# A change to a kernel

A Trainium2 kernel in Tile. Each change is traced through the code before it is run; then its result is given, and at the end why.

## The inputs

From the reference program:

~~~python
D_MODEL = 1024
BATCH = 1
SEQ = 512
DEPTH = 1
PLE_DIM = 256
DN_HEADS = 4
DN_HEAD_DIM = 128
DN_WIDTH = DN_HEADS * DN_HEAD_DIM
CONV_WIDTH = 4
CHUNK = 64
DA_HEADS = 4
DA_HEAD_DIM = 64
DA_V_DIM = 2 * DA_HEAD_DIM
DA_QK_WIDTH = DA_HEADS * 2 * DA_HEAD_DIM
DA_WIDTH = DA_HEADS * DA_V_DIM
Q_BLOCK = 128
N_GROUPS = 4
EXPERTS_PER_GROUP = 4
N_EXPERTS = N_GROUPS * EXPERTS_PER_GROUP
TOP_K_IN_GROUP = 2
EXPERT_FF = 256
IN_SIZES = (3 * DN_WIDTH, DN_WIDTH, DN_HEADS, DN_HEADS, DA_QK_WIDTH, DA_QK_WIDTH, DA_WIDTH, 2 * D_MODEL)
IN_DIM = sum(IN_SIZES)
LN_EPS = 1e-5
RMS_EPS = 1e-6
kernel_name = 'hybrid_deltanet_diffattn_hmoe_deepnorm'
_first_inputs = setup_inputs
_narrow_inputs = setup_inputs
~~~

The reference program's inputs, by name, type and shape:

~~~text
x: float32 [1, 512, 1024]
p: float32 [1, 1, 512, 256]
emb_ln_g: float32 [1024]
emb_ln_b: float32 [1024]
w_in: float32 [1, 1024, 5640]
b_in: float32 [1, 5640]
conv_w: float32 [1, 4, 1536]
dn_a_log: float32 [1, 4]
dn_dt_bias: float32 [1, 4]
dn_norm_w: float32 [1, 128]
w_dn_o: float32 [1, 512, 1024]
da_lq1: float32 [1, 64]
da_lk1: float32 [1, 64]
da_lq2: float32 [1, 64]
da_lk2: float32 [1, 64]
da_subln_w: float32 [1, 128]
w_da_o: float32 [1, 512, 1024]
w_out: float32 [1, 1024, 1024]
ln1_g: float32 [1, 1024]
ln1_b: float32 [1, 1024]
w_router_group: float32 [1, 1024, 4]
b_router_group: float32 [1, 4]
w_router_expert: float32 [1, 1024, 16]
b_router_expert: float32 [1, 16]
w_exp_gate: float32 [1, 16, 1024, 256]
w_exp_up: float32 [1, 16, 1024, 256]
w_exp_down: float32 [1, 16, 256, 1024]
w_ple_gate: float32 [1, 1024, 1024]
b_ple_gate: float32 [1, 1024]
w_ple_proj: float32 [1, 256, 1024]
ln2_g: float32 [1, 1024]
ln2_b: float32 [1, 1024]
~~~

## The kernel

This version passes the check below. Parts that the changes do not touch are left out, as marked.

~~~python
import math
from contextlib import ExitStack, contextmanager
import concourse.bass as bass
import concourse.tile as tile
from concourse import mybir
from concourse._compat import with_exitstack
F32 = mybir.dt.float32
F32R = mybir.dt.float32r
BF16 = mybir.dt.bfloat16
I32 = mybir.dt.int32
AF = mybir.ActivationFunctionType
OP = mybir.AluOpType
AX = mybir.AxisListType
PSUM = bass.MemoryType.PSUM
DRAM = bass.MemoryType.DRAM
S = 512
D = 1024
NT = 4
NE = 16
# ... lines 20 to 25 left out
PW = 504
C_EMBG, C_EMBB, C_BIN, C_CONV, C_DNW, C_SUB = 0, 8, 16, 56, 104, 105
NCOL = 106
R_ALOG, R_DT, R_LQ, R_LK = 0, 4, 8, 136
R_BB, R_BPG = 264, 784
R_EG, R_EB, R_G1, R_B1, R_G2, R_B2 = 1828, 2852, 3876, 4900, 5924, 6948
NROW = 7972
K_ID, K_U, K_ONE, K_CAP, K_M1, K_M2, K_IOTA, K_PID = 0, 128, 256, 384, 512, 576, 640, 768
K_DESC = 773
# ... lines 35 to 48 stand in the diff
def weave(main, side, per):
    n = 0
    live = True
    for _ in main:
        n += 1
        if live and n % per == 0:
            live = next(side, None) is not None
    for _ in side:
        pass
@with_exitstack
def block_kernel(ctx, tc, x, pT, wA, wB, wO, wM, wPG, wPP, wE, wD, cols, rows, consts, out):
    nc = tc.nc
    PE, DVE, ACT, POOL = nc.tensor, nc.vector, nc.scalar, nc.gpsimd
    cp = ctx.enter_context(tc.tile_pool(name="cp", bufs=1))
    bp = ctx.enter_context(tc.tile_pool(name="bp", bufs=NB))
    sp = ctx.enter_context(tc.tile_pool(name="sp", bufs=3))
    mps = ExitStack()
    mp = mps.enter_context(tc.tile_pool(name="mp", bufs=NM))
    pg = ctx.enter_context(tc.tile_pool(name="pg", bufs=3, space=PSUM))
    pt = ctx.enter_context(tc.tile_pool(name="pt", bufs=5, space=PSUM))
    dp = ctx.enter_context(tc.tile_pool(name="dp", bufs=1, space=DRAM))
    n_tiles = [0]
    mids = [mp]
    def nm(base):
        n_tiles[0] += 1
        return f"{base}_{n_tiles[0]}"
    def big(shape, dt=F32, name="big"):
        return bp.tile([128] + list(shape), dt, name=nm(name), tag="B")
    def mid(shape, dt=F32, name="mid"):
        return mids[-1].tile([128] + list(shape), dt, name=nm(name), tag="M")
    def small(w, dt=F32, name="small"):
        return cp.tile([128, w], dt, name=nm(name))
    def tiny(w, name, dt=F32):
        return sp.tile([128, w], dt, name=name, tag="tiny4")
    def bank(name="ps"):
        return pt.tile([128, 512], F32, name=nm(name), tag="T")
    def gbank(name="pg"):
        return pg.tile([128, 512], F32, name=nm(name), tag="G")
    def h4(ap):
        return ap.rearrange("p (h d) -> p h d", h=4)
    def bc(ap2, n):
        return ap2.rearrange("p (h o) -> p h o", o=1).to_broadcast([128, 4, n])
    def row_ap(off, n):
        return bass.AP(tensor=rows.tensor, offset=rows.offset + off, ap=[[0, 128], [1, n]])
    @contextmanager
    def strict(*engines):
# ... lines 95 to 97 left out
        for eng in engines:
            mine = [i for i in traced[n0:] if i.engine == eng.engine]
            for a_, b_ in zip(mine, mine[1:]):
                tc.add_manual_dep(b_, a_.name, mybir.DependencyInfo(mybir.DependencyClass.NoSync, mybir.DependencyReason.DATA),
# ... lines 102 to 116 left out
    warm = mid([512], BF16, name="warm")
    POOL.memset(warm, 0.0)
    wps = gbank("warmps")
    for _ in range(NWARM):
        PE.matmul(wps, warm[:, 0:128], warm, start=True, stop=True)
    cst = cp.tile([128, NKEEP], F32, name="cst")
    emb = big([2, 1024], name="emb")
    xt = [big([2, 1024], name="x") for _ in range(2)]
# ... lines 125 to 129 left out
    er, sel = mid([512], name="er")[:4], mid([512], name="sel")[:4]
    eh, el_, sr = (mid([512], F32R, name="es")[:4] for _ in range(3))
# ... lines 132 to 135 left out
        DVE.tensor_tensor(el_, er, eh.bitcast(F32), op=OP.subtract)
    def spread_emb(i):
        ps = bank("pse")
        sl = slice((i % 2) * 512, (i % 2 + 1) * 512)
        for j, part in enumerate((eh, el_)):
            PE.matmul(ps, sr[:, i * 128:(i + 1) * 128], part, start=j == 0, stop=j == 1)
        if EC[i] == "A":
            ACT.activation(emb[:, i // 2, sl], ps, AF.Copy)
        else:
            DVE.tensor_copy(emb[:, i // 2, sl], ps)
    col = cp.tile([128, NCOL], F32, name="col")
# ... lines 147 to 150 left out
    iota = cst[:, K_IOTA:K_IOTA + 128]
    pid = cst[:, K_PID:K_PID + 4]
    dummy = cst[:, K_PID + 4:K_PID + 5]
    desc = cst[:, K_DESC:K_DESC + 4]
    half = cp.tile([128, 32], F32, name="half")
    POOL.memset(half[:, :16], -0.5)
    POOL.memset(half[:, 16:], 0.5)
    junk = cp.tile([128, 128], F32, name="junk")
    def pool_pow(out_ap, in_ap, n, neg=True):
        e = half[:, 0:n] if neg else half[:, 16:16 + n]
        POOL.tensor_tensor(out_ap, in_ap, e, op=OP.pow)
    stream = [("PP", 0, wPP, [2, 1024])]
    for c in range(2):
        stream.append(("B", c, wB[c], [8, 260]))
    for c in range(12):
        stream.append(("A", c, wA[c], [8, 256]))
    for a in range(2):
        for j in range(2):
            stream.append(("A", 12 + 4 * a + 2 * j, wA[12 + 4 * a + 2 * j], [8, 256]))
            stream.append(("A", 13 + 4 * a + 2 * j, wA[13 + 4 * a + 2 * j], [8, 256]))
            stream.append(("O", (a, j), wO[a, j], [4, 512]))
    for c in range(4):
# ... lines 173 to 186 stand in the diff
    loads = []
    def flat(ap, nd):
        return ap if nd == 2 else ap.rearrange("p a b -> p (a b)")
    def load_to(n):
        while nload[0] < min(n, len(stream)):
            i = nload[0]
            k, _, src, shp = stream[i]
            raw[i] = big(shp, name="w" + k)
            if i:
                nc.sync.dma_start(flat(raw[i], 3), flat(src, 3))
            else:
# ... lines 198 to 204 stand in the diff
    def split_to(n, lo_eng=DVE):
        while nsplit[0] < min(n, 2 * len(stream)):
            i, j = divmod(nsplit[0], 2)
            k, _, _, shp = stream[i]
            load_to(i + 1)
            n2, w = shp[0] // 2, shp[1]
            r = raw[i][:, j * n2:(j + 1) * n2, :]
# ... lines 212 to 215 left out
            if j:
                raw.pop(i)
            nsplit[0] += 1
    def weights(kind, idx, loads=3, splits=2):
        n = where[kind, idx]
        n2 = stream[n][3][0] // 2
        load_to(n + 1 + loads)
        def get(k, sl=slice(None)):
            j, kk = divmod(k, n2)
            split_to(2 * n + j + 1 + splits)
            hl = parts[n, j]
            return hl[:, 0, kk, sl], hl[:, 1, kk, sl]
        return get
    def mm3(ps, n, term):
        for i in range(n):
            (lh, ll), (rh, rl) = term(i)
            PE.matmul(ps, lh, rh, start=i == 0, stop=False)
            PE.matmul(ps, lh, rl, start=False, stop=False)
            PE.matmul(ps, ll, rh, start=False, stop=i == n - 1)
            yield 1
    for ch in "prw01c32":
# ... lines 237 to 239 left out
        elif ch == "c":
            load_c0()
        elif ch == "p":
            nc.sync.dma_start(ptile, pT)
        elif ch == "w":
# ... lines 245 to 252 left out
    bb = [mid([260], name="bb") for _ in range(2)]
    for i in range(2):
        nc.sync.dma_start(bb[i], row_ap(R_BB + 260 * i, 260))
    ppd = dp.tile([S, D], F32, name="ppd")
# ... lines 257 to 261 left out
    def ple_proj():
        w = weights("PP", 0, loads=2, splits=0)
        po = [big([2, 1024], name="PPo") for _ in range(2)]
        for t in range(NT):
            tq = slice(t * 128, (t + 1) * 128)
            for nh in range(2):
                ps = gbank()
                sl = slice(nh * 512, (nh + 1) * 512)
                yield from mm3(ps, 2, lambda k: ((pth[:, k, tq], ptl[:, k, tq]), w(k, sl)))
                ACT.activation(po[t // 2][:, t % 2, sl], ps, AF.Copy, scale=0.5 / ALPHA)
            nc.sync.dma_start(ppd[tq, :], po[t // 2][:, t % 2, :])
    hTh = [big([4, 512], F32R, name="hTh") for _ in range(2)]
    hTl = [big([4, 512], F32R, name="hTl") for _ in range(2)]
    h0d = dp.tile([S, D], F32, name="h0d")
# ... lines 276 to 286 left out
    def affine(ht, mu, r, gb):
        DVE.scalar_tensor_tensor(ht, ht, mu, gb[:, 0, :], op0=OP.subtract, op1=OP.mult)
        DVE.scalar_tensor_tensor(ht, ht, r, gb[:, 1, :], op0=OP.mult, op1=OP.add)
    def norm_rows(ht, r, gb, eps=LN_EPS):
        affine(ht, row_stats(ht, r, eps), r, gb)
    def turn_rows(ht, hh, hl, tq):
        for kk in range(2):
            ps = bank("psh")
            for k in range(4):
                PE.transpose(ps[:, k * 128:(k + 1) * 128], ht[:, (kk * 4 + k) * 128:(kk * 4 + k + 1) * 128], ident)
            ACT.activation(hh[kk][:, :, tq], h4(ps), AF.Copy)
            DVE.tensor_tensor(hl[kk][:, :, tq], h4(ps), hh[kk][:, :, tq].bitcast(F32), op=OP.subtract)
# ... lines 299 to 304 left out
    def turn0(t):
        turn_rows(x_rows(t), hTh, hTl, slice(t * 128, (t + 1) * 128))
# ... lines 307 to 309 left out
    def cut0(t):
        return tuple(v[:, t:t + 1] for v in (nmu0, ss0, rstd0))
    def sums0(t):
        nmu, ss, rs = cut0(t)
        z = mus[t] = big([1024], name="z0")
        ACT.activation(z, x_rows(t), AF.Copy, accum_out=nmu)
        DVE.tensor_scalar(nmu, nmu, -1.0 / D, None, op0=OP.mult)
    def squares0(t):
        nmu, ss, rs = cut0(t)
        ACT.activation(mus[t], x_rows(t), AF.Square, bias=nmu, accum_out=ss)
        DVE.tensor_scalar(ss, ss, 1.0 / D, LN_EPS, op0=OP.mult, op1=OP.add)
        pool_pow(rs, ss, 1)
        DVE.tensor_tensor(nmu, nmu, rs, op=OP.mult)
    def bias0(t):
        nmu, _, rs = cut0(t)
        DVE.scalar_tensor_tensor(nmu, mus[t], -1.0, rs, op0=OP.mult, op1=OP.mult)
    def white0(t):
        nmu, _, rs = cut0(t)
        ACT.activation(x_rows(t), x_rows(t), AF.Identity, bias=nmu, scale=rs)
    def hk(k):
        return hTh[k // 4][:, k % 4, :], hTl[k // 4][:, k % 4, :]
    def cut(pair, tq):
        return pair[0][:, tq], pair[1][:, tq]
    ple = ple_proj()
    def ple_steps(n):
        for _ in range(n):
            next(ple, None)
    VB = big([4, 520], name="VB")
    def vda(c, t):
        w = weights("B", c)
        ps = gbank()
        tq = slice(t * 128, (t + 1) * 128)
        steps(mm3(ps[:, :260], 8, lambda k: (cut(hk(k), tq), w(k))))
        DVE.tensor_tensor(VB[:, t, c * 260:(c + 1) * 260], ps[:, :260], bb[c], op=OP.add)
    def token(k):
        eng = POOL if k[-1] == "P" else DVE
        c, n = k[0], int(k.rstrip("P")[1:] or 0)
        if c == "E":
            split_emb()
        elif c == "e":
            spread_emb(n)
        elif c == "m":
            mus[n] = stats0(n)
        elif c == "p":
            split_p(eng)
        elif c == "s":
            split_to(n, eng)
        elif c == "a":
            affine(x_rows(n), mus[n], rstd0[:, n:n + 1], emb)
        elif c == "l":
            ple_steps(n)
        elif c == "u":
            sums0(n)
        elif c == "q":
            squares0(n)
        elif c == "k":
            bias0(n)
        elif c == "w":
            white0(n)
        elif c in "gb":
            eng.tensor_tensor(x_rows(n), x_rows(n), emb[:, c == "b", :], op=OP.mult if c == "g" else OP.add)
        elif c == "t":
            turn0(n)
        elif c == "v":
            vda(n // 10, n % 10)
    HEAD = "E0 pP s2 e1 m0 e3 e2 e0 l1 l1 u1 l1 l1 l1 a0 l1 q1 l1 m3 l1 t0 w1 l1 l1 a3 l1 g1P s3 b1P s4 l99 t3 v00 t1 m2 v13 v11 a2 v01 l1 v03 t2 v10 v02 v12"
    with strict(PE, DVE, ACT, POOL):
        for k in HEAD.split():
            token(k)
    for t in range(NT):
        keep0(t)
    bw3, dnw, nbq, hb, ndum = (small(n, name="k") for n in (12, 2, 4, 16, 1))
    eal = small(4, name="eal")
    with behind(DVE):
# ... lines 384 to 388 left out
        DVE.tensor_scalar(ndum, dummy, -1.0, None, op0=OP.mult)
    with behind(ACT):
        ACT.activation(eal, rw[:, R_ALOG:R_ALOG + 4], AF.Exp)
    def proj(c, use):
        w = weights("A", c)
        for i in range(2):
            ps = gbank()
            yield from mm3(ps, 8, lambda k: (w(k, slice(i * 128, (i + 1) * 128)), hk(k)))
# ... lines 397 to 399 left out
    def conv_to(dst, b0):
        def use(b, ps):
            pad = mid([515], name="pad")
            POOL.memset(pad[:, 0:3], 0.0)
            w = [col[:, C_CONV + 4 * b + j:C_CONV + 4 * b + j + 1] for j in range(4)]
            ACT.activation(pad[:, 3:515], ps, AF.Identity, bias=bcol(b))
            acc = mid([512], name="acc")
            ACT.activation(acc, ps, AF.Identity, bias=bw3[:, b:b + 1], scale=w[3])
            for j in range(3):
                DVE.scalar_tensor_tensor(acc, pad[:, j:j + 512], w[j], acc, op0=OP.mult, op1=OP.add)
            th = mid([512], name="th")
            ACT.activation(th, acc, AF.Tanh, scale=0.5)
            DVE.scalar_tensor_tensor(dst[:, b - b0, :], th, 1.0, acc, op0=OP.add, op1=OP.mult)
# ... lines 413 to 419 left out
    b2 = cp.tile([128, 4, 4], F32, name="b2")
    ACT.activation(b2, VB[:, :, 256:260], AF.Tanh, scale=0.5)
    DVE.tensor_scalar(b2, b2, 1.0, 0.5, op0=OP.add, op1=OP.mult)
    ax = cp.tile([128, 4, 4], F32, name="ax")
    DVE.tensor_tensor(ax, VB[:, :, 516:520],
                      rw[:, R_DT:R_DT + 4].rearrange("p (o h) -> p o h", o=1).to_broadcast([128, 4, 4]), op=OP.add)
    aa = cp.tile([128, 4, 4], F32, name="aa")
    DVE.scalar_tensor_tensor(aa, ax, -1.0, ax, op0=OP.mult, op1=OP.max)
    ACT.activation(aa, aa, AF.Exp, scale=-1.0)
    DVE.tensor_scalar(aa, aa, 1.0, None, op0=OP.add)
    ACT.activation(aa, aa, AF.Ln)
    gg = cp.tile([128, 4, 4], F32, name="gg")
    DVE.scalar_tensor_tensor(gg, ax, 0.0, aa, op0=OP.max, op1=OP.add)
    DVE.scalar_tensor_tensor(gg, gg, -1.0, eal.rearrange("p (o h) -> p o h", o=1).to_broadcast([128, 4, 4]),
# ... lines 434 to 436 left out
    oeps, ww, nw, sv = (small(16, name="s") for _ in range(4))
    b2f = b2.rearrange("p a b -> p (a b)")
    PT = big([4, 4, 128], name="PT")
    AT = big([4, 4, 128], name="AT")
    X = big([4, 4, 128], name="X")
# ... lines 442 to 445 left out
    PBd = dp.tile([4, 4, 4, 32, 32], F32, name="PBd")
    XBd = dp.tile([4, 4, 4, 32, 32], F32, name="XBd")
    def hcol(a, c, h):
        return a[:, c * 4 + h:c * 4 + h + 1]
    def prep_k():
# ... lines 451 to 472 left out
        DVE.tensor_tensor(ww, rc, b2f, op=OP.mult)
        DVE.tensor_scalar(nw, ww, -1.0, None, op0=OP.mult)
        DVE.tensor_scalar(se, se, 0.25, None, op0=OP.mult)
        pool_pow(sv, se, 16, neg=False)
        yield 1
        for c in range(4):
            tk = slice(c * 128, (c + 1) * 128)
            psr = bank("psr")
            for h in range(4):
                PE.matmul(psr[:, h * 128:(h + 1) * 128], g2[:, c * 4 + h:c * 4 + h + 1].to_broadcast([128, 128]), upper,
                          start=True, stop=True)
            E = AT[:, c]
# ... lines 485 to 526 left out
    def zgate(b, ps):
        zb = mid([512], name="zb")
        ACT.activation(zb, ps, AF.Identity, bias=bcol(b))
        th = mid([512], name="zth")
        ACT.activation(th, zb, AF.Tanh, scale=0.5)
# ... lines 532 to 542 left out
    def inverse():
# ... lines 544 to 552 left out
        for c in range(4):
            tk = slice(c * 128, (c + 1) * 128)
# ... lines 555 to 558 left out
            DVE.transpose(T[:, c].rearrange("p a b -> p (a b)"), X[:, c].rearrange("p a b -> p (a b)"))
# ... lines 560 to 566 left out
        mk = cst[:, K_M1:K_M1 + 64].rearrange("p (o n s) -> p o n s", o=1, n=2).to_broadcast([128, 4, 2, 32])
        Zs = []
        for c in range(4):
# ... lines 570 to 572 left out
            Z = mid([4, 128], name="Z")
            POOL.memset(Z, 0.0)
            DVE.tensor_tensor(ev(Z), q4(pz[:, 0:256]), mk, op=OP.mult)
            Zs.append(Z)
            yield 1
        for c in range(4):
            Z, Xc, Tc = Zs[c], X[:, c], T[:, c]
# ... lines 580 to 587 left out
        for c in range(4):
# ... lines 589 to 591 left out
            Z = mid([4, 64], name="Z2")
            ACT.activation(Z[64:128].rearrange("p h s -> p (h s)"), pz[64:128, 0:256], AF.Copy)
            Zs.append(Z)
            yield 1
        for c in range(4):
            px = bank("px")
            for h in range(4):
                PE.matmul(px[0:64, h * 64:(h + 1) * 64], Zs[c][64:128, h, :], X[64:128, c, h, 64:128], start=True, stop=True)
            ACT.activation(X[0:64, c, :, 64:128], px[0:64, 0:256].rearrange("p (h s) -> p h s", h=4), AF.Copy)
            yield 1
    def scan():
        ST = None
        for c in range(4):
            tk = slice(c * 128, (c + 1) * 128)
            c4 = slice(c * 4, c * 4 + 4)
# ... lines 607 to 609 left out
            vs = mid([4, 128], name="vs")
# ... lines 611 to 622 left out
            for h in range(4):
                PE.matmul(py[:, h * 128:(h + 1) * 128], X[:, c, h, :], vs[:, h, :], start=True, stop=True)
            vt = mid([4, 128], name="vt")
            DVE.tensor_tensor(vt, h4(py), bc(ww[:, c4], 128), op=OP.mult)
            yield 1
            if c < 3:
# ... lines 629 to 631 left out
                SN = mid([4, 128], name="ST")
# ... lines 633 to 638 left out
            if c:
# ... lines 640 to 642 left out
                os_ = mid([4, 128], name="os")
# ... lines 644 to 663 left out
    def split_o(c, po):
        tk = slice(c * 128, (c + 1) * 128)
        oh, ol = OHL[0]
        f = mid([4, 128], name="of")
# ... lines 668 to 684 left out
    ltm = mid([2, 64], name="ltm")
    lqk = mid([256], name="lqk")
# ... lines 687 to 689 left out
    DVE.tensor_reduce(lsum[:, 0:2], ltm, axis=AX.X, op=OP.add)
# ... lines 691 to 698 left out
    LO, HI = slice(0, 64), slice(64, 128)
    def attention():
        OHL[1] = (big([4, 512], F32R, name="AH"), big([4, 512], F32R, name="AL"))
        st = {}
        def prep(h):
            q, k = QA[:, h, :], KA[:, h, :]
            kl = mid([512], F32R, name="kl")
            for m, (own, other) in enumerate(((LO, HI), (HI, LO))):
                qs, ks = mid([512], F32R, name="qs"), mid([512], F32R, name="ks")
# ... lines 708 to 710 left out
                POOL.tensor_copy(ks[other], ks[own])
# ... lines 712 to 715 left out
        def score(i):
            h, qt = divmod(i, 4)
            n = (qt + 1) * 128
            tq = slice(qt * 128, (qt + 1) * 128)
# ... lines 720 to 722 left out
            for m, own in enumerate((LO, HI)):
                qs, ks = st["q", h, m], st["k", h, m]
                ps = bank("psc")
                PE.matmul(ps[:, :n], qs[:, tq], ks[:, :n], start=True, stop=False)
                PE.matmul(ps[:, :n], qs[own, tq], kl[own, :n], start=False, stop=True)
                tt = mid([512], name="tt")
# ... lines 729 to 732 left out
                P01.append(tt)
# ... lines 734 to 737 left out
        def turn(i):
            qt = i % 4
            a = st.pop(("a", i))
# ... lines 741 to 743 left out
            aT = mid([512], name="aT")
            ACT.activation(aT[:, :(qt + 1) * 128], ps[:, :(qt + 1) * 128], AF.Copy)
            st["aT", i] = aT
        def value(i):
# ... lines 748 to 750 left out
            po, aT = st["po", h], st.pop(("aT", i))
# ... lines 752 to 755 left out
            if qt == 3:
# ... lines 757 to 764 left out
                on = mid([4, 128], name="on")
                DVE.tensor_tensor(on, h4(po), bc(r4, 128), op=OP.mult)
                st["on", h] = on
        def finish(h):
            on = st.pop(("on", h))
            ps = bank("pot")
            for t in range(4):
                PE.transpose(ps[:, t * 128:(t + 1) * 128], on[:, t, :], ident)
            oh, ol = OHL[1][0][:, h, :], OHL[1][1][:, h, :]
            f = mid([512], name="of")
            DVE.tensor_scalar(f, ps, dnw[:, 1:2], None, op0=OP.mult)
            ACT.activation(oh, ps, AF.Copy, scale=dnw[:, 1:2])
            DVE.tensor_tensor(ol, f, oh.bitcast(F32), op=OP.subtract)
        prep(0)
        for i in range(19):
# ... lines 780 to 790 left out
            if i >= 6 and (i - 6) % 4 == 0:
                finish((i - 6) // 4)
                yield 1
    M1 = [big([4, 512], name="M1") for _ in range(2)]
    MHL = {}
    def mixing(a):
        for j in range(2):
            ths = []
            def gate(b, ps):
                th = mid([512], name="gth")
                ACT.activation(th, ps, AF.Tanh, bias=hb[:, b - 24:b - 23], scale=0.5)
                ths.append(th)
            for jj in range(2):
                yield from proj(12 + 4 * a + 2 * j + jj, gate)
            w = weights("O", (a, j))
            xh, xl = OHL[a]
            for i in range(4):
                ps = gbank()
                sl = slice(i * 128, (i + 1) * 128)
                yield from mm3(ps, 4, lambda k: (w(k, sl), (xh[:, k, :], xl[:, k, :])))
                m1 = M1[j][:, i, :]
                if a == 0:
                    DVE.scalar_tensor_tensor(m1, ths[i], 1.0, ps, op0=OP.add, op1=OP.mult)
                else:
                    DVE.scalar_tensor_tensor(ths[i], ths[i], 1.0, ps, op0=OP.add, op1=OP.mult)
                    DVE.tensor_tensor(m1, m1, ths[i], op=OP.add)
                    mh, ml = MHL[0][j][:, i, :], MHL[1][j][:, i, :]
                    ACT.activation(mh, m1, AF.Copy)
                    DVE.tensor_tensor(ml, m1, mh.bitcast(F32), op=OP.subtract)
    weave(mixing(0), attention(), 2)
# ... lines 821 to 832 stand in the diff
    h1d = dp.tile([S, D], F32, name="h1d")
    H1H = [big([4, 512], F32R, name="H1H") for _ in range(2)]
    H1L = [big([4, 512], F32R, name="H1L") for _ in range(2)]
    rstd1 = small(4, name="rstd1")
# ... lines 837 to 843 stand in the diff
        tq = slice(t * 128, (t + 1) * 128)
        ps = gbank()
        w = [weights("M", 2 * nh + i, loads=4, splits=3) for i in range(2)]
        steps(mm3(ps, 8, lambda k: (cut(two(MH, ML, k), tq), w[k // 4](k % 4))))
        s1 = h1[t // 2][:, t % 2, nh * 512:(nh + 1) * 512]
        DVE.scalar_tensor_tensor(s1, ps, 0.5 / ALPHA, s1, op0=OP.mult, op1=OP.add)
    def ln1_rows(t):
        tq = slice(t * 128, (t + 1) * 128)
# ... lines 852 to 858 stand in the diff
        n = PGW[c]
        c0 = sum(PGW[:c])
        w = weights("PG", c, loads=PGL)
        tq = slice(t * 128, (t + 1) * 128)
        ps = gbank()
        steps(mm3(ps[:, :n], 8, lambda k: (cut(two(H1H, H1L, k), tq), w(k, slice(0, n)))))
        o = 20 if c == 0 else 0
        if c == 0:
            DVE.tensor_tensor(LG[:, t, :], ps[:, :20], bpg[:, 0:20], op=OP.add)
        return ps, n, o, c0
    def gate_p_use(c, t, ps, n, o, c0):
        xb = mid([262], name="xb")
        d0 = c0 + o - 20
        e0 = d0 - PW * (c // 2)
        pp = PP[c // 2][:, t, e0:e0 + n - o]
# ... lines 874 to 886 stand in the diff
        wout(1, t)
        ln1_rows(t)
        if t >= 1:
            ln1_turn(t - 1)
    RT = {}
    def route():
        def t3(n, name, dt=F32):
            return cp.tile([128, 4, n], dt, name=nm(name))
        def t1(name):
            return cp.tile([128, 4], F32, name=nm(name))
        def b3(a, n):
            return a.rearrange("p (t o) -> p t o", o=1).to_broadcast([128, 4, n])
        descb = desc.rearrange("p (o e) -> p o e", o=1).to_broadcast([128, 4, 4])
        def first_max(src, name):
            m = t1(name + "m")
            DVE.tensor_reduce(m, src, axis=AX.X, op=OP.max)
            q = t3(4, name + "q")
            DVE.tensor_tensor(q, src, b3(m, 4), op=OP.is_equal)
            DVE.tensor_tensor(q, q, descb, op=OP.mult)
# ... lines 906 to 914 stand in the diff
        gs = t1("gs")
        DVE.tensor_reduce(gs, ex, axis=AX.X, op=OP.add)
        DVE.tensor_scalar(gs, gs, 2.0 * ALPHA, None, op0=OP.mult)
        gv = t1("gv")
        DVE.reciprocal(gv, gs)
        pr = cp.tile([128, 4, 4, 4], F32, name="rpr")
        l4 = t3(4, "l4")
        for t in range(4):
# ... lines 923 to 931 stand in the diff
        den = t1("den")
        DVE.tensor_scalar(den, x2, 1.0, None, op0=OP.add)
        DVE.reciprocal(den, den)
        W12 = cp.tile([128, 8], F32, name="W12")
        DVE.tensor_tensor(W12[:, 0:4], gv, den, op=OP.mult)
        DVE.tensor_tensor(W12[:, 4:8], W12[:, 0:4], x2, op=OP.mult)
        R = cp.tile([128, 8, 48], F32, name="Rr")
        mx = cp.tile([128, 4, 16], BF16, name="mx")
        for c, o_ in enumerate((o1, o2)):
            for t in range(4):
                DVE.tensor_tensor(R[:, c * 4 + t, 32:48].rearrange("p (g e) -> p g e", g=4),
                                  og[:, t, :].rearrange("p (g o) -> p g o", o=1).to_broadcast([128, 4, 4]),
                                  o_[:, t, :].rearrange("p (o e) -> p o e", o=1).to_broadcast([128, 4, 4]), op=OP.mult)
        DVE.tensor_tensor(mx, R[:, 0:4, 32:48], R[:, 4:8, 32:48], op=OP.add)
        ob = cp.tile([128, 128], BF16, name="ob")
        ub = cp.tile([128, 128], BF16, name="ub")
# ... lines 948 to 951 left out
        pp = bank("ppos")
        PE.matmul(pp[:, 0:64], ub, mx.rearrange("p a b -> p (a b)"), start=True, stop=False)
        for t in range(3):
            PE.matmul(pp[:, (t + 1) * 16:64], ob, mx[:, t:t + 1, :].to_broadcast([128, 3 - t, 16]), start=False, stop=t == 2)
        pc = bank("pcnt")
        for t in range(4):
            PE.matmul(pc[:, 0:16], ob, mx[:, t, :], start=t == 0, stop=t == 3)
        for c in range(2):
            DVE.tensor_tensor(R[:, c * 4:c * 4 + 4, 0:16], R[:, c * 4:c * 4 + 4, 32:48],
# ... lines 961 to 968 stand in the diff
        DVE.tensor_copy(cn[:, 0:16], pc[:, 0:16])
        DVE.tensor_reduce(cn[:, 16:17], cn[:, 0:16], axis=AX.X, op=OP.max)
        ci = cp.tile([128, 17], I32, name="ci")
        DVE.tensor_copy(ci, cn)
        RT["n"], RT["R"], RT["pos"] = ci, R, pos
        yield 1
        RT["g"], RT["s"], RT["w"] = slots(0)
    def slots(b):
        pos = RT["pos"]
        if b:
            pos = sp.tile([128, 8], F32, name="posb", bufs=1)
            DVE.tensor_scalar(pos, RT["pos"], -128.0 * b, None, op0=OP.add)
        pi = bank("pidx")
        for c in range(8):
# ... lines 983 to 1005 stand in the diff
        for kk in range(2):
            ps = bank("psx")
            for k in range(4):
                PE.transpose(ps[:, k * 128:(k + 1) * 128], xr[:, (kk * 4 + k) * 128:(kk * 4 + k + 1) * 128], ident)
            ks = slice(kk * 4, kk * 4 + 4)
            ACT.activation(xT[:, 0, ks, :], h4(ps), AF.Copy)
            if split:
                DVE.tensor_tensor(xT[:, 1, ks, :], h4(ps), xT[:, 0, ks, :].bitcast(F32), op=OP.subtract)
        return xT
    def up(xT, gu, mmul, th=None):
        ps = gbank("pup")
        steps(mmul(ps, 8, lambda k: ((xT[:, 0, k, :], xT[:, 1, k, :]), gu(k))))
        th = mid([512], name="eth") if th is None else th
        ACT.activation(th[:, :256], ps[:, :256], AF.Tanh, scale=0.5)
        DVE.scalar_tensor_tensor(th[:, :256], th[:, :256], 1.0, ps[:, :256], op0=OP.add, op1=OP.mult)
        DVE.tensor_tensor(th[:, 256:], th[:, :256], ps[:, 256:], op=OP.mult)
        return th
    def turn_h(th, split, hT=None):
        ps = bank("psf")
        for f in range(2):
            PE.transpose(ps[:, f * 128:(f + 1) * 128], th[:, 256 + f * 128:256 + (f + 1) * 128], ident)
        hT = mid([2, 2, 128], F32R if split else F32, name="hT") if hT is None else hT
        p3 = ps[:, :256].rearrange("p (k d) -> p k d", k=2)
        ACT.activation(hT[:, 0], p3, AF.Copy)
        if split:
            DVE.tensor_tensor(hT[:, 1], p3, hT[:, 0].bitcast(F32), op=OP.subtract)
        return hT
    def down(hT, dw, wcol, idxs, mmul, keep=None, y=None):
        y = half_slot("y") if keep is None and y is None else y
        for nh in range(2):
            ps = gbank("pdn")
            sl = slice(nh * 512, (nh + 1) * 512)
            steps(mmul(ps, 2, lambda f: ((hT[:, 0, f, :], hT[:, 1, f, :]), dw(f, sl))))
            if keep is not None:
                ACT.activation(keep[:, 0, sl], ps, AF.Copy, scale=wcol)
                DVE.scalar_tensor_tensor(keep[:, 1, sl], ps, wcol, keep[:, 0, sl].bitcast(F32), op0=OP.mult, op1=OP.subtract)
                continue
# ... lines 1043 to 1050 stand in the diff
        gate_p_use(0, t, *gate_p(0, t))
    ln1_turn(3)
    q = gate_p(1, 0)
    p3 = gate_p(0, 3)
    rt = route()
    next(rt)
    gate_p_use(1, 0, *q)
# ... lines 1058 to 1060 left out
        gate_p_use(1, t, *q[t - 1])
    units = [(1, 3)] + [(c, t) for c in (2, 3) for t in range(NT)]
    def unit():
        if units:
            c, t = units.pop(0)
            gate_p_use(c, t, *gate_p(c, t))
    unit()
# ... lines 1068 to 1095 stand in the diff
            PE.matmul(ps, l, r, start=i == 0, stop=i == n - 1)
            yield 1
    def beyond():
        top = nc.values_load(RT["n"][:1, 16:17], min_val=0, max_val=S)
        with tc.If(top > 128):
            gd = dp.tile([3, 128, 16], I32, name="ovg")
            sd = dp.tile([3, 128, 16], I32, name="ovs")
            wd = dp.tile([3, 128, 16], F32, name="ovw")
            for b in range(1, 4):
                tg, ts_, tw = slots(b)
                nc.sync.dma_start(gd[b - 1], tg)
                nc.sync.dma_start(sd[b - 1], ts_)
                nc.sync.dma_start(wd[b - 1], tw)
# ... lines 1109 to 1115 stand in the diff
                for b in range(1, 4):
                    with tc.If(cnt > 128 * b):
                        nc.sync.dma_start(ig, gd[b - 1, :, bass.ds(e, 1)])
                        nc.sync.dma_start(is_, sd[b - 1, :, bass.ds(e, 1)])
                        nc.sync.dma_start(iw, wd[b - 1, :, bass.ds(e, 1)])
# ... lines 1121 to 1162 stand in the diff
                                  stop=e == LAST[1] and i == 1)
                DVE.tensor_tensor_reduce(r[:, sl], ps, r[:, sl], scale=1.0, scalar=0.0, op0=OP.add, op1=OP.add,
                                         accum_out=rs[:, nh:nh + 1])
            nmu, ss, sd, nb = (sp.tile([128, 1], F32, name=n) for n in ("nmu", "ss", "sd", "nb"))
            DVE.tensor_scalar(nmu, rs[:, 0:1], rs[:, 1:2], -1.0 / D, op0=OP.add, op1=OP.mult)
            z = big([1024], name="z")
            ACT.activation(z, r, AF.Square, bias=nmu, accum_out=ss)
            DVE.tensor_scalar(ss, ss, 1.0 / D, LN_EPS / ALPHA ** 2, op0=OP.mult, op1=OP.add)
            pool_pow(sd, ss, 1)
            DVE.tensor_tensor(nb, nmu, sd, op=OP.mult)
            ACT.activation(z, r, AF.Identity, bias=nb, scale=sd)
            for eng, sl in ((DVE, slice(0, CUT)), (POOL, slice(CUT, D))):
                eng.tensor_tensor(z[:, sl], z[:, sl], ln2[:, 0, sl], op=OP.mult)
                eng.tensor_tensor(z[:, sl], z[:, sl], ln2[:, 1, sl], op=OP.add)
            nc.sync.dma_start(out[t * 128:(t + 1) * 128, :], z)
    finish()
    beyond()
def lay_out(i):
# ... lines 1181 to 1195 left out
    wM = np.stack([kblk(wo[kh * 512:(kh + 1) * 512, nh * 512:(nh + 1) * 512]) for nh in range(2) for kh in range(2)])
# ... lines 1197 to 1199 left out
    for j, n in enumerate(PGW):
# ... lines 1201 to 1205 left out
    wD = a["w_exp_down"][0].reshape(16, 2, 128, 1024).transpose(0, 2, 1, 3)
# ... lines 1207 to 1212 left out
    for n, s in enumerate(bstart):
        cols[:, C_BIN + n] = bi[s:s + 128]
    for n, s in enumerate(cstart):
# ... lines 1216 to 1230 left out
    cst[:, K_CAP:K_CAP + 128] = np.where(p <= j, 0.0, -BIG)
# ... lines 1232 to 1239 left out
    cst[:, K_DIST:K_DIST + 512] = np.where(dist >= 0, dist, BIG)
    arrays = {
        "x": a["x"].reshape(S, D), "pT": a["p"].reshape(S, 256).T.reshape(2, 128, S).transpose(1, 0, 2),
        "wA": wA, "wB": wB, "wO": wO, "wM": wM, "wPG": wPG, "wPP": wPP, "wE": wE, "wD": wD,
        "cols": cols, "rows": rows, "consts": cst}
    return {k: np.ascontiguousarray(v) for k, v in arrays.items()}
_ARGS = ["x", "pT", "wA", "wB", "wO", "wM", "wPG", "wPP", "wE", "wD", "cols", "rows", "consts"]
def kernel(**inputs):
# ... lines 1248 to 1253 left out
    out = nc.dram_tensor("out", (S, D), F32, kind="ExternalOutput").ap()
# ... lines 1255 to 1257 left out
    return r.results[0]["out"].reshape(1, S, D)
~~~

## The check

Each version is built for the chip and then run in the instruction-level simulator with its race detector on. The run must end, and the outputs must be finite and agree with the reference within bounds. A version can fail by a data race, a semaphore race, a deadlock, NaN or inf, wrong values, a read of memory that it has not written, or a refusal by the build. The simulator fills memory that was never written with NaN and refuses most reads of bytes that still belong to an earlier tile. Tile gives a tile its slot at its first write; tiles of one tag take their slots in the order in which the code first writes them, while other ready work may be reordered; a deadlock over slots is found when the kernel is built. The race detector takes semaphore waits and drains, with what follows from them, as order. Queue order serves between TensorE's matmuls and transposes, except in the row-tile case below; on another engine it does not order a compute instruction's write after an earlier compute instruction's read, whatever the distance. It also counts as data races, when nothing orders them, two engines on one PSUM bank and 32-partition quadrant, reads included; two matmuls from different row tiles of one tiling mode into one bank and quadrant; and two Pool instructions in which different Q7 cores both read or both write the same 16 partitions, the cores being counted from each operand's start partition. A wait on an engine's compute instruction covers its earlier compute instructions. Most reads of SBUF or PSUM bytes last written under another tensor's name are refused, padding included.

## Change 1, to the kernel above

~~~diff
--- before.py
+++ after.py
@@ -35,14 +35,16 @@
 K_DIST = 780
 NCST = 780 + 512
 NKEEP = 780
-NB, NM, NM2, NX, NY = 19, 16, 7, 3, 2
+NB, NM, NM2, NX, NY = 19, 16, 5, 2, 2
 UE = 4
-IFE, ALLL = 15, 0
+ORD = tuple(4 * g + i for i in range(4) for g in range(4))
+IFE, IY0 = 15, 13
+FAR = 2048.0
 KEEPR = 0
 PREPAT = 0
 POOLS = []
 DEEP, FIRST = 2, 0
-LOADS, SPLITS, PGL, AHEAD, PRE, LSLOPE, LMIN = 7, 3, 8, 3, 4, 0, 3
+LOADS, LATER, SPLITS, PGL, AHEAD, PRE = 6, 8, 3, 8, 2, 4
 def steps(gen):
     for _ in gen:
         pass
@@ -173,14 +175,14 @@
         stream.append(("M", c, wM[c], [4, 512]))
     for c in range(3):
         stream.append(("PG", c, wPG[c], [8, 262]))
-    for e in range(NE):
+    for n, e in enumerate(ORD):
         stream.append(("E", (e, 0), wE[e, 0], [4, 512]))
         stream.append(("E", (e, 1), wE[e, 1], [4, 512]))
-        if 0 < e:
-            stream.append(("D", e - 1, wD[e - 1], [2, 1024]))
-        if e == UE - 1:
+        if n:
+            stream.append(("D", ORD[n - 1], wD[ORD[n - 1]], [2, 1024]))
+        if n == UE - 1:
             stream.append(("PG", 3, wPG[3], [8, 262]))
-    stream.append(("D", NE - 1, wD[NE - 1], [2, 1024]))
+    stream.append(("D", ORD[-1], wD[ORD[-1]], [2, 1024]))
     where = {(k, i): n for n, (k, i, _, _) in enumerate(stream)}
     raw, parts = {}, {}
     nload, nsplit = [0], [0]
@@ -198,7 +200,7 @@
                 for j in range(2):
                     nc.sync.dma_start(raw[i][:, j], src[:, j])
             loads.append(nc.cur_bb.bb.instructions[-1])
-            if i >= where["E", (FIRST, 0)]:
+            if i >= where["E", (ORD[0], 0)]:
                 tc.add_manual_dep(loads[i], loads[i - DEEP].name,
                                   mybir.DependencyInfo(mybir.DependencyClass.Sync, mybir.DependencyReason.DATA), reason="few loads in flight")
             nload[0] += 1
@@ -821,12 +823,23 @@
     h1 = [big([2, 1024], name="h1") for _ in range(2)]
     for t in range(NT):
         nc.sync.dma_start(h1[t // 2][:, t % 2, :], h0d[t * 128:(t + 1) * 128, :])
+    yd = dp.tile([2 * S, D], F32, name="yd")
+    zero = mid([512], name="zero")
+    POOL.memset(zero, 0.0)
+    def clear_planes(z):
+        for i in range(4):
+            nc.sync.dma_start(yd.rearrange("(p a) (b d) -> p (a b) d", p=128, b=2)[:, i * 4:(i + 1) * 4],
+                              z.rearrange("p (o d) -> p o d", o=1).to_broadcast([128, 4, 512]))
+    clear_planes(zero)
     for k in range(2):
         MHL[k] = [big([4, 512], F32R, name="MHL") for _ in range(2)]
     steps(mixing(1))
     mps.close()
     mids.append(ctx.enter_context(tc.tile_pool(name="mq", bufs=NM2)))
     hp = ctx.enter_context(tc.tile_pool(name="hp", bufs=2))
+    XR = [hp.tile([128, 1024], F32, name=f"xr{i}", tag=f"xr{i}", bufs=1) for i in range(NX)]
+    for xr in XR:
+        POOL.memset(xr, 0.0)
     MH, ML = MHL[0], MHL[1]
     ln1 = big([2, 1024], name="ln1")
     nc.sync.dma_start(ln1.rearrange("p a b -> p (a b)"), row_ap(R_G1, 2048))
@@ -837,7 +850,6 @@
     bpg = small(1044, name="bpg")
     nc.sync.dma_start(bpg, row_ap(R_BPG, 1044))
     LG = cp.tile([128, 4, 20], F32, name="LG")
-    acc = dp.tile([S + 128, D], F32, name="acc")
     def two(hi, lo, k):
         return hi[k // 4][:, k % 4, :], lo[k // 4][:, k % 4, :]
     def wout(nh, t):
@@ -852,7 +864,6 @@
         ht = h1[t // 2][:, t % 2, :]
         norm_rows(ht, rstd1[:, t:t + 1], ln1, LN_EPS / ALPHA ** 2)
         nc.sync.dma_start(h1d[tq, :], ht)
-        nc.sync.dma_start(acc[tq, PW:], ht[:, PW:])
     def ln1_turn(t):
         turn_rows(h1[t // 2][:, t % 2, :], H1H, H1L, slice(t * 128, (t + 1) * 128))
     def gate_p(c, t):
@@ -874,13 +885,11 @@
         DVE.tensor_tensor(xb[:, :n - o], ps[:, o:n], bpg[:, c0 + o:c0 + n], op=OP.add)
         ACT.activation(xb[:, :n - o], xb[:, :n - o], AF.Tanh, scale=0.5)
         DVE.scalar_tensor_tensor(pp, xb[:, :n - o], 1.0, pp, op0=OP.add, op1=OP.mult)
-        if c < 2:
-            DVE.tensor_tensor(pp, h1[t // 2][:, t % 2, d0:d0 + n - o], pp, op=OP.add)
-        if c == 1:
-            nc.sync.dma_start(acc[t * 128:(t + 1) * 128, 0:PW], PP[0][:, t, :])
+        hs = h1[t // 2][:, t % 2, d0:d0 + n - o]
+        (DVE if c < 2 else POOL).tensor_tensor(hs, hs, pp, op=OP.add)
     for t in range(NT):
         wout(0, t)
-    PP = [big([4, PW], name="PP"), big([4, D - PW], name="PP")]
+    PP = [big([4, PW], name="PP"), hp.tile([128, 4, D - PW], F32, name="PP1", tag="PP1", bufs=1)]
     for i, p_ in enumerate(PP):
         nc.sync.dma_start(p_, ppd[:, PW * i:PW + (D - PW) * i].rearrange("(t p) d -> p t d", p=128))
     for t in range(NT):
@@ -906,9 +915,9 @@
             f = t1(name + "f")
             DVE.tensor_reduce(f, q, axis=AX.X, op=OP.max)
             DVE.tensor_tensor(q, q, b3(f, 4), op=OP.is_equal)
-            return m, q
+            return m, q, f
         rl = LG[:, :, 0:4]
-        m, og = first_max(rl, "rg")
+        m, og, _ = first_max(rl, "rg")
         ex = t3(4, "ex")
         DVE.tensor_tensor(ex, rl, b3(m, 4), op=OP.subtract)
         ACT.activation(ex, ex, AF.Exp)
@@ -923,9 +932,9 @@
             DVE.tensor_tensor(pr[:, t], LG[:, t, 4:20].rearrange("p (g e) -> p g e", g=4),
                               og[:, t, :].rearrange("p (g o) -> p g o", o=1).to_broadcast([128, 4, 4]), op=OP.mult)
             DVE.tensor_reduce(l4[:, t, :], pr[:, t].rearrange("p g e -> p e g"), axis=AX.X, op=OP.add)
-        m1, o1 = first_max(l4, "r1")
+        m1, o1, f1 = first_max(l4, "r1")
         DVE.scalar_tensor_tensor(l4, o1, -BIG, l4, op0=OP.mult, op1=OP.add)
-        m2, o2 = first_max(l4, "r2")
+        m2, o2, f2 = first_max(l4, "r2")
         x2 = t1("x2")
         DVE.tensor_tensor(x2, m2, m1, op=OP.subtract)
         ACT.activation(x2, x2, AF.Exp)
@@ -961,8 +970,12 @@
                               pp[:, 0:64].rearrange("p (t e) -> p t e", t=4), op=OP.mult)
         pos = cp.tile([128, 8], F32, name="pos")
         DVE.tensor_reduce(pos, R[:, :, 0:16], axis=AX.X, op=OP.add)
-        for c in range(2):
-            DVE.tensor_tensor(R[:, c * 4:c * 4 + 4, 0:16], R[:, c * 4:c * 4 + 4, 32:48], b3(pid, 16), op=OP.mult)
+        rid = cp.tile([128, 8], F32, name="rid")
+        for c, (a_, b_) in enumerate(((f1, f2), (f2, f1))):
+            r_ = rid[:, c * 4:c * 4 + 4]
+            DVE.tensor_tensor(r_, a_, b_, op=OP.is_lt)
+            DVE.scalar_tensor_tensor(r_, r_, float(S), pid, op0=OP.mult, op1=OP.add)
+            DVE.tensor_tensor(R[:, c * 4:c * 4 + 4, 0:16], R[:, c * 4:c * 4 + 4, 32:48], b3(r_, 16), op=OP.mult)
         DVE.tensor_tensor(R[:, :, 16:32], R[:, :, 32:48],
                           W12.rearrange("p (t o) -> p t o", o=1).to_broadcast([128, 8, 16]), op=OP.mult)
         cn = cp.tile([128, 17], F32, name="cn")
@@ -983,23 +996,27 @@
             oh = sp.tile([128, 128], F32, name="oh", tag="oh")
             DVE.tensor_scalar(oh, iota, pos[:, c:c + 1], None, op0=OP.is_equal)
             PE.matmul(pi[:, 0:48], oh, RT["R"][:, c, :], start=c == 0, stop=c == 7)
+        tf = cp.tile([128, 16], F32, name=nm("tf"))
+        DVE.tensor_scalar(tf, pi[:, 32:48], -FAR, FAR, op0=OP.mult, op1=OP.add)
+        DVE.tensor_tensor(tf, tf, pi[:, 0:16], op=OP.add)
+        to = cp.tile([128, 16], F32, name=nm("to"))
+        DVE.tensor_scalar(to, pi[:, 0:16], float(S), -float(S), op0=OP.is_ge, op1=OP.mult)
+        DVE.tensor_tensor(to, to, tf, op=OP.add)
         tg = cp.tile([128, 16], I32, name=nm("tg"))
-        DVE.tensor_copy(tg, pi[:, 0:16])
+        DVE.tensor_copy(tg, to)
         tw = cp.tile([128, 16], F32, name=nm("tw"))
         DVE.tensor_copy(tw, pi[:, 16:32])
-        tf = cp.tile([128, 16], F32, name=nm("tf"))
-        DVE.tensor_scalar(tf, pi[:, 32:48], ndum, dummy, op0=OP.mult, op1=OP.add)
-        DVE.tensor_tensor(tf, tf, pi[:, 0:16], op=OP.add)
         ts_ = cp.tile([128, 16], I32, name=nm("ts"))
         DVE.tensor_copy(ts_, tf)
         if not b:
-            RT["row"] = tf
+            RT["row"] = to
         return tg, ts_, tw
     def half_slot(name):
-        return hp.tile([128, 1024], F32, name=nm(name), tag=name, bufs=NX if name == "xr" else NY)
-    def gather(idxg, xr=None):
-        xr = half_slot("xr") if xr is None else xr
-        POOL.indirect_dma_start(out=xr, out_offset=None, in_=h1d, in_offset=bass.IndirectOffsetOnAxis(ap=idxg, axis=0))
+        return hp.tile([128, 1024], F32, name=nm(name), tag=name, bufs=NY)
+    def gather(idxg, n):
+        xr = XR[n % NX]
+        POOL.indirect_dma_start(out=xr, out_offset=None, in_=h1d, in_offset=bass.IndirectOffsetOnAxis(ap=idxg, axis=0),
+                                bounds_check=S - 1, oob_is_err=False)
         return xr
     def turn_x(xr, split, xT=None):
         xT = big([2, 8, 128], F32R if split else F32, name="xT") if xT is None else xT
@@ -1043,8 +1060,8 @@
             ACT.activation(y[:, sl], ps, AF.Copy, scale=wcol)
         if keep is not None:
             return
-        POOL.indirect_dma_start(out=acc, out_offset=bass.IndirectOffsetOnAxis(ap=idxs, axis=0), in_=y, in_offset=None,
-                                compute_op=OP.add)
+        POOL.indirect_dma_start(out=yd, out_offset=bass.IndirectOffsetOnAxis(ap=idxs, axis=0), in_=y, in_offset=None,
+                                bounds_check=2 * S - 1, oob_is_err=False)
     def ecol(n, e):
         return RT[n][:, e:e + 1]
     for t in range(3):
@@ -1068,28 +1085,26 @@
     next(rt)
     q = gate_p(*units[0])
     steps(rt)
-    rows_of = {e: gather(ecol("g", e)) for e in range(AHEAD)}
+    rows_of = {n: gather(ecol("g", ORD[n]), n) for n in range(AHEAD)}
     gate_p_use(*units.pop(0), *q)
     for _ in range(PRE - 1):
         unit()
-    zero = mid([512], name="zero")
-    POOL.memset(zero, 0.0)
-    for i in range(2):
-        nc.sync.dma_start(acc[S:S + 128, i * 512:(i + 1) * 512], zero)
     xTs = {0: turn_x(rows_of.pop(0), True)}
     hTs = {}
     def ahead(e):
-        return max(LOADS - int(e * LSLOPE), LMIN)
-    def finish_expert(e):
-        down(hTs.pop(e), weights("D", e, loads=ahead(e), splits=SPLITS), ecol("w", e), ecol("s", e), mm3)
+        return LOADS if e < UE + 5 else LATER
+    def finish_expert(n):
+        e = ORD[n]
+        down(hTs.pop(n), weights("D", e, loads=ahead(n), splits=SPLITS), ecol("w", e), ecol("s", e), mm3)
     LAST = (NE - 2, NE - 1)
     to_row, ykeep = {}, {}
-    def keep_expert(e):
-        to_row[e] = big([4, 128], F32R, name="to_row")
-        ykeep[e] = big([2, 1024], F32R, name="ykeep")
+    def keep_expert(n):
+        e = ORD[n]
+        to_row[n] = big([4, 128], F32R, name="to_row")
+        ykeep[n] = big([2, 1024], F32R, name="ykeep")
         for t in range(NT):
-            DVE.tensor_scalar(to_row[e][:, t, :], iota, 128.0 * t, RT["row"][:, e:e + 1], op0=OP.add, op1=OP.is_equal)
-        down(hTs.pop(e), weights("D", e), ecol("w", e), None, mm3, keep=ykeep[e])
+            DVE.tensor_scalar(to_row[n][:, t, :], iota, 128.0 * t, RT["row"][:, e:e + 1], op0=OP.add, op1=OP.is_equal)
+        down(hTs.pop(n), weights("D", e), ecol("w", e), None, mm3, keep=ykeep[n])
     def mm1(ps, n, term):
         for i in range(n):
             (l, _), (r, _) = term(i)
@@ -1109,7 +1124,10 @@
             we = [big([4, 512], name="we") for _ in range(2)]
             wd_ = big([2, 1024], name="wd")
             xT, th, hT = big([2, 8, 128], name="xT"), mid([512], name="eth"), mid([2, 2, 128], name="hT")
-            xr, y = half_slot("xr"), half_slot("y")
+            y = half_slot("y")
+            zero = mid([512], name="zero")
+            POOL.memset(zero, 0.0)
+            clear_planes(zero)
             ig, is_, iw = tiny(1, "ig", I32), tiny(1, "is", I32), tiny(1, "iw")
             with tc.For_i(0, NE, 1) as e:
                 cnt = nc.values_load(RT["n"][:1, bass.ds(e, 1)], min_val=0, max_val=S)
@@ -1121,42 +1139,55 @@
                         for kh in range(2):
                             nc.sync.dma_start(flat(we[kh], 3), wE[bass.ds(e, 1), kh].rearrange("o p a b -> (o p) (a b)"))
                         nc.sync.dma_start(flat(wd_, 3), wD[bass.ds(e, 1)].rearrange("o p a b -> (o p) (a b)"))
-                        turn_x(gather(ig, xr), False, xT)
+                        turn_x(gather(ig, 0), False, xT)
                         up(xT, lambda k: (we[k // 4][:, k % 4, :], None), mm1, th)
                         turn_h(th, False, hT)
                         down(hT, lambda f, sl: (wd_[:, f, sl], None), iw, is_, mm1, y=y)
-            finish()
-    for e in range(NE):
-        if e + AHEAD < NE:
-            rows_of[e + AHEAD] = gather(ecol("g", e + AHEAD))
-        if e == IFE:
-            at = [big([2, 1024], name="at") for _ in range(2)]
+            finish(False)
+    def add_plane(i):
+        at = [big([2, 1024], name="at") for _ in range(2)]
+        for t in range(NT):
+            a_, r = at[t // 2][:, t % 2, :], h1[t // 2][:, t % 2, :]
+            nc.sync.dma_start(a_, yd[i * S + t * 128:i * S + (t + 1) * 128, :])
+            cut_ = 512 if i else 0
+            if cut_:
+                DVE.tensor_tensor(r[:, :cut_], r[:, :cut_], a_[:, :cut_], op=OP.add)
+            POOL.tensor_tensor(r[:, cut_:], r[:, cut_:], a_[:, cut_:], op=OP.add)
+    for n, e in enumerate(ORD):
+        if n + AHEAD < NE:
+            rows_of[n + AHEAD] = gather(ecol("g", ORD[n + AHEAD]), n + AHEAD)
+        if n == IY0:
+            add_plane(0)
+        if n == IFE:
             ln2 = big([2, 1024], name="ln2")
-        gus = [weights("E", (e, i), loads=ahead(e), splits=SPLITS) for i in range(2)]
-        th = up(xTs.pop(e), lambda k: gus[k // 4](k % 4), mm3)
-        if e + 1 < NE:
-            xTs[e + 1] = turn_x(rows_of.pop(e + 1), True)
-        if e - 1 in LAST:
-            keep_expert(e - 1)
-        elif e:
-            finish_expert(e - 1)
-        hTs[e] = turn_h(th, True)
-        if e >= UE:
+        gus = [weights("E", (e, i), loads=ahead(n), splits=SPLITS) for i in range(2)]
+        th = up(xTs.pop(n), lambda k: gus[k // 4](k % 4), mm3)
+        if n + 1 < NE:
+            xTs[n + 1] = turn_x(rows_of.pop(n + 1), True)
+        if n - 1 in LAST:
+            keep_expert(n - 1)
+        elif n:
+            finish_expert(n - 1)
+        hTs[n] = turn_h(th, True)
+        if n >= UE:
             unit()
+    add_plane(1)
     keep_expert(NE - 1)
     nc.sync.dma_start(ln2.rearrange("p a b -> p (a b)"), row_ap(R_G2, 2048))
     CUT = 704
-    def finish():
+    def finish(first=True):
+        if not first:
+            for i in range(2):
+                add_plane(i)
         for t in range(NT):
-            r = at[t // 2][:, t % 2, :]
-            nc.sync.dma_start(r, acc[t * 128:(t + 1) * 128, :])
-            POOL.tensor_tensor(r[:, PW:], r[:, PW:], PP[1][:, t, :], op=OP.add)
-        for t in range(NT):
-            r = at[t // 2][:, t % 2, :]
+            r = h1[t // 2][:, t % 2, :]
             rs = sp.tile([128, 2], F32, name="rs")
             for nh in range(2):
+                sl = slice(nh * 512, (nh + 1) * 512)
+                if not first:
+                    DVE.tensor_reduce(rs[:, nh:nh + 1], r[:, sl], axis=AX.X, op=OP.add)
+                    continue
                 ps = bank("plast")
-                sl = slice(nh * 512, (nh + 1) * 512)
                 for e in LAST:
                     for i in range(2):
                         PE.matmul(ps, to_row[e][:, t, :], ykeep[e][:, i, sl], start=e == LAST[0] and i == 0,
~~~

### Trace

1. Hunks in order.
- Constants: NM2 7→5, NX 3→2, AHEAD 3→2, LOADS 6, LATER 8; new ORD, IY0=13, FAR=2048.
- `stream`: experts in ORD order; load throttle starts at ORD[0]=0.
- New DRAM `yd` [1024,1024], cleared from `zero`; fixed tiles `XR[0..1]` in hp, memset on POOL.
- `acc` and its stores removed.
- `gate_p_use`: gate term added in place into `h1`, on POOL for c≥2; PP[1] moves to hp.
- `first_max` returns f; `rid` = token + 512·flag.
- `slots`: new `to`; empty slots offset by FAR.
- `gather` writes XR[n%2] with bounds check; `down` scatters into `yd` without accumulate.
- `beyond` clears the planes, calls `finish(False)`.
- `add_plane(0)` at n=13, `add_plane(1)` after the loop; `finish` works on `h1`.

2. ORD = 0,4,8,12, 1,5,9,13, 2,6,10,14, 3,7,11,15. Position n holds expert 4·(n%4) + n//4. `weights`, `ecol` and `RT["row"]` take e=ORD[n]; xTs, hTs, to_row, ykeep take n. In `finish`, `for e in LAST` indexes to_row[14], to_row[15], which `keep_expert` fills by n. Consistent: experts 11 and 15.

3. Which plane does an expert write? `q = is_equal * descb`, f = max of q. The values of `desc` come from left-out lines; by use as a first-maximum tiebreak, a lower index has the larger f. For c=0, flag = (f1 < f2): choice 1 has the higher in-group index and goes to plane 1. For c=1 the mirror. o1 and o2 differ because `l4` gets `-BIG` on o1, so exactly one choice per token has flag 1. Each yd row has at most one writer: indices are unique within one scatter and across scatters.

4. Is plane 0 complete at n=13? Plane 0 receives the lower in-group index, so index 0, 1 or 2, positions 0..11. `finish_expert(n - 1)` at n=12 scatters position 11. `add_plane(0)` at the top of n=13 follows it. Positions 12 and 13 (experts 3, 7; index 3) always write plane 1, at n=13 and n=14 top of the branch: n=13 gives finish_expert(12), n=14 gives finish_expert(13), n=15 gives keep_expert(14). `add_plane(1)` follows all of them. Rows for experts 11 and 15 stay zero in plane 1 and arrive through `plast`. Every term is counted once.

5. Index arithmetic. Filled slot, token 37, plane 1: pi[0:16]=549, pi[32:48]=1, tf = -2048+2048+549 = 549; to = (549≥512)·(-512)+549 = 37. Empty slot: pi=0, tf=2048, to=2048. Gather bound 511 and scatter bound 1023 both skip 2048. `to_row` compares iota+128t ≤ 511 with `to`, so empty slots match nothing. Each DVE op has one PSUM tensor input: `tensor_tensor(tf, tf, pi[...])` one, `to` ops one or none. The Trainium skill, PSUM — Partial Sum Buffer, allows one.

6. Skipped rows in XR: who writes them? `POOL.memset(xr, 0.0)` writes both tiles under their own names before the first gather. Later skipped rows hold an earlier expert's finite rows; the weight `tw` is 0 there, the scatter skips them, and `ykeep` holds 0. No NaN enters the `plast` matmul.

7. XR reuse in trace order. Before the loop: gather 0→XR0, gather 1→XR1, `turn_x(rows_of.pop(0))` reads XR0. n=0: gather 2→XR0, after that read. Then turn_x(1) reads XR1. n=1: gather 3→XR1, then turn_x(2) reads XR0. n=13: gather 15→XR1 after turn_x(13) at n=12; turn_x(14) reads XR0; n=14: turn_x(15) reads XR1. Each overwrite follows its reader in trace order, and Tile derives the write-after-read wait from the tile's access history.

8. `clear_planes`. The view is [128, 16, 512]: a=8 rows per p, b=2, (a b) stride 512 contiguous. Four DMAs of 4 slices cover all 16. The source repeats with step 0 inside a partition; the Trainium skill, DMA: Bandwidth & Descriptors, says a source may repeat. The destination names each element once. `yd` is a pool tile, so clear, scatter and read are ordered through its history. The first `zero` comes from mp before `mps.close()`; it holds one of 16 slots until four DMAs finish, which wait on the memset.

9. In-place update of `h1`. Does a gate add precede a reader that needs the plain value? `ln1_rows` stores h1d for all t first. `gate_p_use(0, t)` for t=0..2 follows ln1_turn(0..2). `ln1_turn(3)` comes next; the use of `p3` lies in left-out lines 1058 to 1060, and `p3` itself is formed after `ln1_turn(3)`. Gathers read h1d, not h1. No reader sees the altered rows early.

10. Units left: 9 in the list; one `unit()`, one pop, three more leave 4, namely (3,0..3), run at n=4..7. All gate adds precede `add_plane(0)`. POOL operands `hs`, `pp`, `r`, `a_` are SBUF, all starting at partition 0, so each Q7 core keeps its own 16 partitions. In `add_plane(1)` DVE takes columns 0:512 and POOL 512:1024, disjoint bytes.

11. Removed waits: the accumulate chain on `acc`, the zero rows S..S+128 and the late PP[1] add go. No remaining printed line names `acc` as a DRAM tile; `dummy`/`ndum` remain defined.

12. Space per partition. hp before: xr 3×4 KiB + y 2×4 KiB = 20 KiB. After: XR 8, y 8, PP1 4·520·4 = 8320 B, total about 24.1 KiB. mq slot: largest mid after the switch is [512] or [2,2,128] fp32, 2 KiB; 7→5 frees 4096 B. Net: +4224 −4096 = +128 B, plus `rid` and four `to` tiles, under 0.5 KiB in cp. The full total cannot be formed from the printed lines; growth is small.

13. Slots of tag B (19). h1's two tiles now live to the end; PP[1] leaves the tag; `at` is no longer long-lived in the main path. Early loop: h1 2, H1H/H1L 4 until n=7, xT 2, PP[0] until (1,3), loads ahead 6, split parts per left-out lines 212 to 215. After n=8 the four H1 tiles are free and LATER adds 2. At n=13 `at` adds 2, released after POOL adds that wait on earlier scatters. At the end: h1 2, ln2 1, to_row/ykeep 4, at 2, z. The count stays near the old one; the allocation of parts is not printed.

14. Slots of tag M in mq (5). Live at once: xb, th, hT of n and n−1: th(n) lives from `up` to `turn_h`, hT(n−1) until `down`, xb briefly. At most 4. In `beyond`: th, hT, zero = 3. Fits.

15. `beyond`, when a count exceeds 128. `finish()` left in `r` (h1) the full pre-norm sum, since `tensor_tensor_reduce` writes `r[:, sl]` and z is separate. Planes are cleared, overflow slots scatter to unique rows, both planes are added, sums recomputed with `tensor_reduce`. B tiles inside: we 2, wd 1, xT 1, at 4, z, with h1 and ln2. Fits. `gather(ig, 0)` uses XR0, written before.

16. Weighing. No printed line gives a certain fault. The riskiest new access is the transpose of XR rows that the gather skips, closed by `POOL.memset(xr, 0.0)`; next is the early read of plane 0, closed by the ordering in step 4, which rests on `desc` descending. Residual risks are the B-tag slot count and SBUF space, whose totals are not printed. The version is expected to pass.

Verdict before the run: it passes the check (chance of passing: 66 in 100).

### Result

The version passed the check.

## Why change 1 passed

A near version deadlocked:

~~~text
DeadlockException: Deadlock detected!
Tile sE_703_4820 (needed by I-4821, InstActivation from kernel.py::215) is waiting for a slot of tag 'B' of pool 'bp' (bufs=19); all of that tag's slots are held by H1H_529_3544, H1H_530_3545, H1L_531_3546, H1L_532_3547, PP_548_3678, h1_479_3111, h1_480_3112, sPG_686_4748, sPG_694_4780, wD_672_4679, wD_691_4776, wD_701_4817, wE_661_4619, wE_662_4621, wE_680_4716, wE_681_4718, wE_699_4813, wE_700_4815, xT_688_4761.
If the tiles on a line above must be live at the same time, raise bufs= for their tag or give some of them another tag.
  line 1286, in kernel: with _tile.TileContext(nc) as tc:
~~~

From that version to this one:

~~~diff
--- before.py
+++ after.py
@@ -36,5 +36,5 @@
 NCST = 780 + 512
 NKEEP = 780
-NB, NM, NM2, NX, NY = 19, 16, 7, 3, 2
+NB, NM, NM2, NX, NY = 19, 16, 5, 2, 2
 UE = 4
 ORD = tuple(4 * g + i for i in range(4) for g in range(4))
@@ -45,5 +45,5 @@
 POOLS = []
 DEEP, FIRST = 2, 0
-LOADS, SPLITS, PGL, AHEAD, PRE, LSLOPE, LMIN = 7, 3, 8, 3, 4, 0, 3
+LOADS, LATER, SPLITS, PGL, AHEAD, PRE = 6, 8, 3, 8, 2, 4
 def steps(gen):
     for _ in gen:
@@ -890,5 +890,5 @@
     for t in range(NT):
         wout(0, t)
-    PP = [big([4, PW], name="PP"), big([4, D - PW], name="PP")]
+    PP = [big([4, PW], name="PP"), hp.tile([128, 4, D - PW], F32, name="PP1", tag="PP1", bufs=1)]
     for i, p_ in enumerate(PP):
         nc.sync.dma_start(p_, ppd[:, PW * i:PW + (D - PW) * i].rearrange("(t p) d -> p t d", p=128))
@@ -1093,5 +1093,5 @@
     hTs = {}
     def ahead(e):
-        return max(LOADS - int(e * LSLOPE), LMIN)
+        return LOADS if e < UE + 5 else LATER
     def finish_expert(n):
         e = ORD[n]
~~~

The tightest place is tag B of pool `bp` (19 slots) in the early expert loop. `h1` now lives until `finish`, adding 2 long-lived tiles while H1H and H1L still wait for the units (3,0..3) at n=4..7.

The rule comes from the message: a tile waits for ever if every slot of its tag is held by tiles that must be live at the same time as it. In the near version the holders are H1H 2, H1L 2, PP 1, h1 2, sPG 2, wD 3, wE 6, xT 1, which makes 19. `sE_703_4820`, a split weight part, gets no slot. This is likely `up` at n=4, where `load_to(n + 1 + loads)` with 7 leaves 9 raw tiles: that expert's two and seven ahead. `PP_548_3678` is likely `PP[1]`, read until unit (3,3), which is traced after that `up`.

Two lines give the 2 slots back. `hp.tile([128, 4, D - PW], F32, name="PP1", tag="PP1", bufs=1)` takes `PP[1]` out of the tag, and `LOADS` 6 holds one raw tile fewer: 17 holders instead of 19. `return LOADS if e < UE + 5 else LATER` raises the depth to 8 only from n=9, after the four H1 tiles are released. Whether one of the two changes alone suffices: not run.

On a chip. No chip run of this version is shown, and a pass in the simulator leaves that open.

The trace in hindsight. Step 13 touched the deciding place but never summed it. "The count stays near the old one" can be made exact from printed lines: `h1` +2, `PP[1]` −1, `LOADS` −1, net 0. The near version, at +2, deadlocks. Step 16 ranked the skipped XR rows as riskiest and left B slots as a residual doubt; the near run shows the thin margin lay in the B slots.

Steps 3 and 4 guessed a descending `desc`; steps 9 and 13 rested on left-out lines. The pass settles slot counts and SBUF space, and supports the `desc` guess. No message shows whether the `top > 128` branch of step 15 executed.

To carry over. When a change lengthens the life of tiles in a shared tag that also holds prefetched weights, list the holders at the busiest loop trip and sum them against `bufs`. Where some allocations are not visible, sum the gains and losses against the version that builds.
